# A change to a kernel

A Trainium2 kernel in Tile. Each change is traced through the code before it is run; then its result is given, and at the end why.

## The inputs

From the reference program:

~~~python
D_MODEL = 1024
BATCH = 1
SEQ = 512
DEPTH = 1
MEM_LEN = 256
HG_HEADS = 4
HG_KEY_DIM = 128
HG_VAL_DIM = 128
HG_KW = HG_HEADS * HG_KEY_DIM
HG_VW = HG_HEADS * HG_VAL_DIM
HG_CHUNK = 64
ATT_Q_HEADS = 8
ATT_KV_HEADS = 2
ATT_GROUP = ATT_Q_HEADS // ATT_KV_HEADS
ATT_HEAD_DIM = 64
ATT_QW = ATT_Q_HEADS * ATT_HEAD_DIM
ATT_KVW = ATT_KV_HEADS * ATT_HEAD_DIM
WINDOW = 128
ATT_BLOCK = 128
ROPE_THETA = 500000.0
ROT_DIM = ATT_HEAD_DIM // 4
MEM_HEADS = 4
MEM_HEAD_DIM = D_MODEL // MEM_HEADS
D_FF = 2816
CONV_WIDTH = 3
NORM_EPS = 1e-6
IN_SPLITS = (HG_KW, HG_KW, HG_KW, HG_VW, HG_VW, ATT_QW, ATT_KVW, ATT_KVW, D_MODEL, D_MODEL)
IN_COLS = sum(IN_SPLITS)
SPLIT_IDX = [int(c) for c in np.cumsum(IN_SPLITS)[:-1]]
CHUNK = 64
Q_BLOCK = 128
EPS = 1e-6
MLA_HEADS = 8
MLA_NOPE = 64
MLA_ROPE = 32
MLA_V = 64
MLA_Q_RANK = 384
MLA_KV_RANK = 256
ROPE_BASE = 10000.0
MLA_WIDTH = MLA_HEADS * MLA_V
DSA_HEADS = 8
DSA_HEAD_DIM = 64
DSA_WIDTH = DSA_HEADS * DSA_HEAD_DIM
def setup_inputs(seed=0):
    out = dict(first_inputs(seed))
    for name, value in second_inputs(seed + 1).items():
        if name != "x":
            out[name + "_2"] = value
    return out
def setup_inputs(seed=0):
    import zlib
    import numpy as np
    out = dict(_drawn_inputs(seed))
    spreads = {}
    factors = {'norm_mix': 4.625,
     'lower_bounds': 3.299,
     'hg_norm': 6.87,
     'attn_sink': 8.0,
     'norm_mem': 8.0,
     'norm_mem_kv': 8.0,
     'norm_ffn': 3.68,
     'conv_b': 8.0,
     'final_norm': 2.766,
     'norm_g_2': 4.432,
     'g_q_lat_2': 8.0,
     'g_kv_lat_2': 8.0}
    for name, (base, spread) in spreads.items():
        noise = np.random.default_rng([zlib.crc32(name.encode()), seed]).standard_normal(out[name].shape)
        drawn = base * np.exp(spread * noise) if base else spread * noise
        out[name] = __import__('jax').numpy.asarray(drawn.astype(out[name].dtype))
    for name, factor in factors.items():
        out[name] = (out[name] * factor).astype(out[name].dtype)
    return out
~~~

## The kernel

This version passes the check below. Parts that the changes do not touch are left out, as marked.

~~~python
from contextlib import ExitStack
import ml_dtypes
import numpy as np
import concourse.bass as bass
import concourse.bacc as _bacc
import concourse.tile as tile
from concourse import mybir
from concourse import mybir as _mybir
from concourse import tile as _tile
from concourse.bass_utils import run_bass_kernel_spmd as _run
F32 = mybir.dt.float32
F32R = mybir.dt.float32r
BF = mybir.dt.bfloat16
U8 = mybir.dt.uint8
I32 = mybir.dt.int32
AF = mybir.ActivationFunctionType
ALU = mybir.AluOpType
AX = mybir.AxisListType
PSUM = bass.MemoryType.PSUM
DRAM = bass.MemoryType.DRAM
P = 128
S = 512
NB = 4
NEG = -1.0e30
GONE = -3.0e38
T5_STEPS = (8, 12, 16, 23, 32, 46, 64, 91)
def _vec_layout():
    names = [("norm_mix", 8), ("norm_mem", 8), ("norm_mem_kv", 8), ("norm_ffn", 8),
             ("final_norm", 8), ("norm_g_2", 8), ("final_g_2", 8), ("g_q_lat_2", 3),
             ("g_kv_lat_2", 2), ("hg_norm", 4), ("lower_bounds", 16), ("conv_w", 66),
             ("conv_b", 22)]
    off, o = {}, 0
    for n, c in names:
        off[n] = (o, c)
        o += c
    return off, o
VOFF, VCOLS = _vec_layout()
def _ap(t, off, dims):
    return bass.AP(tensor=t.tensor, offset=t.offset + off,
                   ap=[list(t.ap[0])] + [list(d) for d in dims])
class _Norm:
    def __init__(self, k, nt, gain, width, count, name, gain_sq=None):
        self.k, self.nt, self.gain, self.count, self.width = k, nt, gain, count, width
        self.XH = k.big(nt, width, F32R, name + "H")
        self.XL = k.big(nt, width, F32R, name + "L")
        self.gain_sq = gain_sq
        self.acc = [k.nrm.tile([P, S], F32, name=name + f"ssq{i}", tag="ssq")
                    for i in range(2 if gain_sq is not None else 1)]
        self.name = name
    def feed(self, d, h, dve=False):
        k, nc = self.k, self.k.nc
        w = self.width
        xh, xl = self.XH(d), self.XL(d)
        nc.scalar.activation(xh, h, AF.Copy, scale=self.gain[:, d:d + 1])
        nc.vector.scalar_tensor_tensor(xl, h, self.gain[:, d:d + 1], xh.bitcast(F32),
                                       op0=ALU.mult, op1=ALU.subtract)
        for i, a in enumerate(self.acc):
            s = 1.0 if i == 0 else self.gain_sq[:, d:d + 1]
            if d == 0:
                nc.scalar.activation(a[:, :w], h, AF.Square, scale=s)
            else:
                sq = k.small("sq")
                if dve:
                    nc.vector.tensor_tensor(sq[:, :w], h, h, op=ALU.mult)
                else:
                    nc.scalar.activation(sq[:, :w], h, AF.Square, scale=s)
                nc.gpsimd.tensor_tensor(a[:, :w], a[:, :w], sq[:, :w], op=ALU.add)
    def finish(self):
        k, nc = self.k, self.k.nc
        nb = self.width // P
        pt = k.pt.tile([P, S], F32, name="pst", tag="t")
# ... lines 72 to 75 left out
        ms = k.tiny.tile([P, 4], F32, name="ms", tag="ms")
        nc.vector.tensor_scalar(ms[:, :nb], pt[:, :nb], 1.0 / self.count, k.eps,
                                op0=ALU.mult, op1=ALU.add)
        rT = k.nrm.tile([P, 4], F32, name=self.name + "rT", tag="rT", bufs=4)
        nc.gpsimd.tensor_tensor(rT[:, :nb], ms[:, :nb], k.mhalf[:, :nb], op=ALU.pow)
        self.r1 = rT
        if len(self.acc) > 1:
            m2 = k.tiny.tile([P, 4], F32, name="ms2", tag="ms")
            sq = k.tiny.tile([P, 4], F32, name="rsq", tag="ms")
# ... lines 85 to 88 left out
            r2 = k.tiny.tile([P, 4], F32, name="r2", tag="ms")
            nc.gpsimd.tensor_tensor(r2, m2, k.mhalf[:, :4], op=ALU.pow)
            rT2 = k.nrm.tile([P, 4], F32, name=self.name + "rTT", tag="rT", bufs=4)
# ... lines 92 to 94 left out
    def bcast(self, rT=None):
        k, nc = self.k, self.k.nc
        rT = self.rT if rT is None else rT
        nb = self.width // P
        pb = k.pt.tile([P, S], F32, name="pbc", tag="t")
        for b in range(nb):
            nc.tensor.transpose(pb[:, b * P:(b + 1) * P],
                                rT[:, b:b + 1].to_broadcast([P, P]), k.ident)
        rbc = k.nrm.tile([P, S], F32, name=self.name + "rbc", tag="rbc", bufs=2)
        nc.scalar.copy(rbc[:, :self.width], pb[:, :self.width])
        return rbc
class _Kernel:
    eps = 1e-6
    def __init__(self, ctx, tc, a):
        self.tc, self.nc, self.a = tc, tc.nc, a
        pool = lambda n, b, **kw: ctx.enter_context(tc.tile_pool(name=n, bufs=b, **kw))
# ... lines 111 to 122 left out
    def big(self, nt, width, dt, name):
        per = 2048 // width
        ts = [self.s8.tile([P, per, width], dt, name=f"{name}{i}", tag="s8")
              for i in range(-(-nt // per))]
        f = lambda d: ts[d // per][:, d % per, :]
        f.tiles = ts
        return f
    def small(self, name, dt=F32):
        return self.s2.tile([P, S], dt, name=name, tag="s2")
    def consts(self):
        nc, a = self.nc, self.a
        c = lambda n, s, dt: self.const.tile(s, dt, name=n)
# ... lines 135 to 149 left out
    def late_consts(self):
        nc, a = self.nc, self.a
        c = lambda n, s, dt: self.const.tile(s, dt, name=n)
        self.ident = c("ident", [P, P], F32)
        nc.sync.dma_start(self.ident, a["c_ident"])
        self.identb = c("identb", [P, P], BF)
        nc.sync.dma_start(self.identb, a["c_identb"])
        self.pens = c("pens", [P, 3, P], BF)
        nc.sync.dma_start(self.pens, a["c_pens"])
        self.sink = c("sinkb", [P, 8], F32)
        nc.sync.dma_start(self.sink, a["sink"].partition_broadcast(P))
    def level_masks(self):
        nc = self.nc
        self.masks = self.const.tile([P, 7, P], U8, name="masks")
        mk = self.s8.tile([P, 7, P], F32, name="masksf", tag="s8")
        nc.sync.dma_start(mk, self.a["c_masks"])
        nc.gpsimd.tensor_copy(self.masks, mk)
    def new_h(self):
        self.h = self.big(8, S, F32, "h")
    def load_h(self, src):
        self.new_h()
        for d in range(8):
            self.nc.sync.dma_start(self.h(d), src[d])
    def preload(self, src):
        raw = self.wr.tile([P, 1024], F32, name="wraw", tag="wr")
        self.nc.sync.dma_start(raw, self.a[src[0]][src[1]])
        self.raw[src] = raw
    def vec(self, n):
        o, c = VOFF[n]
        return self.vecs[:, o:o + c]
    def slab(self, src):
        if src in self.ready:
            return self.ready.pop(src)
        nc = self.nc
        if src not in self.raw:
            self.preload(src)
        raw = self.raw.pop(src)
        H = self.wh.tile([P, 1024], F32R, name="wH", tag="wh")
        nc.scalar.copy(H, raw)
        L = self.wh.tile([P, 1024], F32R, name="wL", tag="wl")
        nc.vector.tensor_tensor(L, raw, H.bitcast(F32), op=ALU.subtract)
        return H, L
    def mm3(self, out, AH, AL, BH, BL, start, stop):
        mm = self.nc.tensor.matmul
        mm(out, lhsT=AH, rhs=BH, start=start, stop=False)
        mm(out, lhsT=AH, rhs=BL, start=False, stop=False)
        mm(out, lhsT=AL, rhs=BH, start=False, stop=stop)
    def proj_f(self, src, XH, XL, width=S, nk=8):
        H, L = self.slab(src)
        ps = self.pm.tile([P, S], F32, name="mm", tag="mm")
        for kt in range(nk):
            c = slice(kt * P, (kt + 1) * P)
            self.mm3(ps[:, :width], H[:, c], L[:, c], XH(kt), XL(kt), kt == 0, kt == nk - 1)
        return ps
    def lead(self, N, srcs):
        ps = []
        for i, src in enumerate(srcs):
            ps.append(self.proj_f(src, N.XH, N.XL))
            if i == 0:
                N.finish()
            elif i == 1:
                rbc = N.bcast()
        return ps, rbc
    def proj_t(self, srcs, XH, XL, evac, nblk=NB):
        sl = [self.slab(s) for s in srcs]
        nk = 4 * len(srcs)
        for half in range(nblk // 2):
            ps = self.pm.tile([P, 2, 256], F32, name="mmt", tag="mm")
            for b in range(2):
                t = slice((half * 2 + b) * P, (half * 2 + b + 1) * P)
                for kt in range(nk):
                    H, L = sl[kt // 4]
# ... lines 222 to 226 left out
    def split(self, H, L, x):
        self.nc.scalar.copy(H, x)
        self.nc.vector.tensor_tensor(L, x, H.bitcast(F32), op=ALU.subtract)
    def interleave(self, main, sides):
        main = list(main)
        n = len(main)
        sides = [list(s) for s in sides]
        pos = [0] * len(sides)
        for i, m in enumerate(main):
            m()
            for j, s in enumerate(sides):
                lim = (i + 1) * len(s) // n
                while pos[j] < lim:
                    s[pos[j]]()
                    pos[j] += 1
    @staticmethod
    def pipeline(units):
        steps = []
        n = len(units)
        for i in range(n + 2):
            def f(i=i):
                if i < n:
                    units[i][0]()
                if 0 <= i - 1 < n:
                    units[i - 1][1]()
                if 0 <= i - 2 < n:
                    units[i - 2][2]()
                    if units[i - 2][3] is not None:
                        units[i - 2][3]()
            steps.append(f)
        return steps
    def exps(self, st, src, w, nm, scale=1.0):
        st["pe"] = self.small("pexp")
        st["den"] = self.tiny.tile([P, 1], F32, name="den", tag="den")
        self.nc.scalar.activation(st["pe"][:, :w], src, AF.Exp, bias=nm, scale=scale,
                                  accum_out=st["den"])
    def probs(self, st, w, dst):
        nc = self.nc
        rec = self.tiny.tile([P, 1], F32, name="rec", tag="rec")
        nc.vector.reciprocal(rec, st["den"])
        pn = self.small("pn")
        nc.vector.tensor_scalar(pn[:, :w], st["pe"][:, :w], rec, None, op0=ALU.mult)
        pt = self.pt.tile([P, 4, P], F32, name="ptr", tag="t")
        for b in range(w // P):
            nc.tensor.transpose(pt[:, b, :], pn[:, b * P:(b + 1) * P], self.ident)
        nc.scalar.copy(dst, pt[:, 0:w // P, :])
    def negmax(self, src):
        nm = self.tiny.tile([P, 1], F32, name="nm", tag="nm")
        self.nc.vector.tensor_reduce(nm, src, axis=AX.X, op=ALU.max, negate=True)
        return nm
    def lower_bounds(self):
        nc = self.nc
        lb = self.vec("lower_bounds").rearrange("p (d l c) -> p d l c", d=2, l=2)
        t = lambda n: self.const.tile([P, 2, 4], F32, name=n)
# ... lines 281 to 294 left out
    def rope_tables(self):
        nc, a = self.nc, self.a
        t = lambda n, dt=F32: self.const.tile([P, NB, 8], dt, name=n)
        posi = self.const.tile([P, NB], I32, name="posi")
        nc.scalar.dma_start(posi, a["positions"].rearrange("o (n p) -> p (o n)", p=P))
        invf = self.const.tile([P, 8], F32, name="invf")
        nc.scalar.dma_start(invf, a["c_invf"].partition_broadcast(P))
        pos = self.const.tile([P, NB], F32, name="posf")
# ... lines 303 to 324 left out
    def gla_prep(self, z):
# ... lines 326 to 332 left out
        tot = self.s8.tile([P, 2048], F32, name="tot", tag="s8")
        qk = self.s8.tile([P, 2, 1024], F32, name="qk", tag="s8")
# ... lines 335 to 339 left out
        QQ, KK = qk[:, 0], qk[:, 1]
# ... lines 341 to 346 left out
        A = self.s8.tile([P, 4, S], F32, name="glaA", tag="s8")
        return dict(tot=tot, QQ=QQ, KK=KK, q=q, ks=zf, A=A)
    def gla_level(self, g, l):
# ... lines 350 to 352 left out
        QQ, KK, A, tot = g["QQ"], g["KK"], g["A"], g["tot"]
        sel = lambda t: _ap(t, 0, [[2 * hh, nb // 2], [S + hh, 2], [1, hh]])
        diag = _ap(A, 0, [[640, 4], [1, P]])
        v3 = lambda t: t.rearrange("p (a b c) -> p a b c", b=2, c=hh)
        if l <= 6:
            kc = self.small("glkc")
            nc.scalar.copy(v3(kc), sel(KK))
            self.gla_keys(g, l, sel)
            ps = self.ps.tile([P, 4, P], F32, name="glS", tag="s")
# ... lines 362 to 365 left out
            if l == 0:
                nc.scalar.copy(diag, ps)
                pd = self.ps.tile([P, 4, P], F32, name="glD", tag="s")
# ... lines 369 to 378 left out
        elif l == 7:
            ps = self.ps.tile([P, 4, P], F32, name="glS7", tag="s")
# ... lines 381 to 389 left out
        else:
            for half in range(2):
                ps = self.ps.tile([P, 2, 256], F32, name="glS8", tag="s")
# ... lines 393 to 398 left out
    def gla_keys(self, g, l, sel):
        nb = S >> l
        base = 2048 - (2048 >> l)
        tot, KK = g["tot"], g["KK"]
        tk = _ap(tot, base + nb + 1, [[2, nb // 2], [-(nb + 1), 2], [0, 1 << l]])
        self.nc.gpsimd.tensor_tensor(sel(KK), sel(KK), tk, op=ALU.mult)
    def gla_queries(self, g, l, sel):
        nc = self.nc
        nb = S >> l
        base = 2048 - (2048 >> l)
        tot, QQ = g["tot"], g["QQ"]
        tq = _ap(tot, base + 1, [[2, nb // 2], [nb - 1, 2], [0, 1 << l]])
        nc.vector.tensor_tensor(sel(QQ), sel(QQ), tq, op=ALU.mult)
        nxt = base + 2 * nb
        nc.vector.tensor_tensor(tot[:, nxt:nxt + nb], _ap(tot, base, [[2, nb]]),
                                _ap(tot, base + 1, [[2, nb]]), op=ALU.mult)
    def gla_out(self, g, h, vR, orec, pst):
        nc = self.nc
        po = self.pt.tile([P, S], F32, name="glO", tag="t")
# ... lines 418 to 423 left out
        pst = self.pt.tile([P, S], F32, name="glst", tag="t")
# ... lines 425 to 427 left out
        ms = self.tiny.tile([P, 4], F32, name="oms", tag="ms")
        nc.vector.tensor_scalar(ms, pst[:, :4], 1.0 / 128, self.eps, op0=ALU.mult, op1=ALU.add)
        rT = self.tiny.tile([P, 4], F32, name="orT", tag="ms")
        nc.gpsimd.tensor_tensor(rT, ms, self.mhalf[:, :4], op=ALU.pow)
        return rT
    def gla_gate(self, h, rT, orec, G, RH, RL):
        nc = self.nc
        pb = self.pt.tile([P, S], F32, name="obc", tag="t")
        for b in range(4):
            nc.tensor.transpose(pb[:, b * P:(b + 1) * P], rT[:, b:b + 1].to_broadcast([P, P]),
                                self.ident)
        og = self.small("og")
        nc.vector.tensor_tensor(og, orec[:, h, :], G[:, h, :], op=ALU.mult)
        o2 = self.small("og2")
        nc.vector.tensor_tensor(o2, og, pb, op=ALU.mult)
        self.split(RH[:, h, :], RL[:, h, :], o2)
    def silu_from(self, out, z, gain=None):
        nc = self.nc
        th = self.small("sth")
        nc.scalar.activation(th, z, AF.Tanh, scale=0.5)
        t2 = self.small("st2")
        nc.vector.scalar_tensor_tensor(t2, th, 1.0, z, op0=ALU.add, op1=ALU.mult)
        if gain is None:
            nc.vector.tensor_scalar(out, t2, 0.5, None, op0=ALU.mult)
        else:
            nc.vector.tensor_scalar(out, t2, 0.5, gain, op0=ALU.mult, op1=ALU.mult)
    def gate(self, out, ps, rbc):
        nc = self.nc
        z = self.small("gz")
        nc.vector.tensor_tensor(z, ps, rbc, op=ALU.mult)
        th = self.small("gth")
        nc.scalar.activation(th, z, AF.Tanh, scale=0.5)
        nc.scalar.activation(out, th, AF.Copy, scale=0.5, bias=0.5)
# ... lines 461 to 474 left out
    def win_unit(self, n, j, kv, st, after):
# ... lines 476 to 481 left out
        def scores():
            s = u["s"] = self.ps.tile([P, S], F32, name="wS", tag="s")
            nc.tensor.matmul(s[:, :w], lhsT=st["qF"][r, j, n * P:(n + 1) * P],
                             rhs=st["kF"][r, lo:hi + 1, :], start=True, stop=False)
            if n > 0:
                nc.tensor.matmul(s[:, 0:P], lhsT=self.identb, rhs=self.pens[:, 0, :],
                                 start=False, stop=n == NB - 1)
            if n < NB - 1:
                nc.tensor.matmul(s[:, w - P:w], lhsT=self.identb, rhs=self.pens[:, 1, :],
                                 start=False, stop=True)
            c = 2 * j + kv
            nc.vector.tensor_copy(s[:, w:w + 1], self.sink[:, c:c + 1])
        def exps():
            s = u["s"]
            self.exps(u, s[:, :w + 1], w + 1, self.negmax(s[:, :w + 1]))
        def probs():
            if j == 0 and kv == 0:
                st["PT"] = [self.s8.tile([P, 4, 4, P], F32, name=f"wPT{i}", tag="s8")
                            for i in range(2)]
            self.probs(u, w, st["PT"][kv][:, 0:nb, j, :])
        return scores, exps, probs, after
    def win_out(self, n, PTs, vA, OH, OL):
        nc = self.nc
        lo, hi = max(0, n - 1), min(NB - 1, n + 1)
        o = self.pt.tile([P, 4, P], F32, name="wO", tag="t")
        for b in range(hi - lo + 1):
            for kv in range(2):
                nc.tensor.matmul(o[64 * kv:64 * kv + 64], lhsT=vA[:, lo + b, kv * 64:kv * 64 + 64],
                                 rhs=PTs[kv][:, b, :, :], start=b == 0, stop=b == hi - lo)
        c = slice(n * P, (n + 1) * P)
        self.split(OH[:, :, c], OL[:, :, c], o)
    def mixers(self):
        nc, a = self.nc, self.a
        N = _Norm(self, 8, self.vec("norm_mix"), S, 1024, "n1")
# ... lines 516 to 521 left out
        for i in range(3):
            ps0.append(self.pm.tile([P, S], F32, name="mm", tag="mm"))
        XH, XL = N.XH, N.XL
# ... lines 525 to 534 left out
        def fproj(i):
            return self.proj_f(("w1f", i), XH, XL)
        def evz(h, i):
            def f():
                ps = fproj(3 * h + i) if h else ps0[i]
                if i == 0:
                    zs[h] = self.s8.tile([P, 4, S], F32, name="zh", tag="s8")
                    nc.vector.scalar_tensor_tensor(zs[h][:, 0, :], ps, 0.5 * 128 ** -0.5, rbc,
                                                   op0=ALU.mult, op1=ALU.mult)
                else:
                    nc.vector.tensor_tensor(zs[h][:, i, :], ps, rbc, op=ALU.mult)
            return f
        gl = {}
        st = {}
        def ir_chunk(ch):
            def f():
                if ch == 0:
                    st["vR"] = self.s8.tile([P, NB, S], F32, name="vR", tag="s8")
                vR = st["vR"]
                self.proj_t([("w1t", 2 * ch), ("w1t", 2 * ch + 1)], XH, XL,
                            lambda b, ps: nc.scalar.activation(
                                vR[:, b, ch * 256:(ch + 1) * 256], ps, AF.Copy,
                                scale=rT[:, b:b + 1]))
            return f
        def kv_chunk():
            st["kA"] = self.s8.tile([P, NB, S], F32, name="kvA", tag="s8")
            kA = st["kA"]
            self.proj_t([("w1t", 4), ("w1t", 5)], XH, XL,
                        lambda b, ps: nc.scalar.activation(kA[:, b, 0:256], ps, AF.Copy,
                                                           scale=rT[:, b:b + 1]))
        def qa_chunk(ch):
            def f():
                if ch == 0:
                    st["qA"] = self.s8.tile([P, NB, S], F32, name="qA", tag="s8")
                qA = st["qA"]
                self.proj_t([("w1t", 6 + 2 * ch), ("w1t", 7 + 2 * ch)], XH, XL,
                            lambda b, ps: nc.scalar.activation(
                                qA[:, b, ch * 256:(ch + 1) * 256], ps, AF.Copy,
                                scale=rT[:, b:b + 1]))
            return f
        def gr_tile(h):
            def f():
                if h == 0:
                    st["G"] = self.s8.tile([P, 4, S], F32, name="G", tag="s8")
                ps = fproj(12 + h)
                z = self.small("gr")
                nc.vector.tensor_tensor(z, ps, rbc, op=ALU.mult)
                self.silu_from(st["G"][:, h, :], z, self.vec("hg_norm")[:, h:h + 1])
            return f
        self.sg = {}
        def gate_tile(i, d):
            def f():
                e = d * 2 + i
                if e % 4 == 0:
                    st["sg"] = self.s8.tile([P, 4, S], F32, name="sg", tag="s8")
                o = self.sg[i, d] = st["sg"][:, e % 4, :]
                self.gate(o, fproj(16 + 8 * i + d), rbc)
            return f
        def gla_steps(h):
            def prep():
                if h == 0:
                    st["orec"] = self.s8.tile([P, 4, S], F32, name="orec", tag="s8")
                self.gla_h = h
                gl[h] = self.gla_prep(zs[h])
            steps = [prep]
            for l in range(9):
                steps.append(lambda l=l: self.gla_level(gl[h], l))
            return steps
        def gla_tail(h):
            def out():
                gl["r", h] = self.gla_out(gl[h], h, st["vR"], st["orec"], None)
            def gate():
                if h == 0:
                    st["RH"] = self.s8.tile([P, 4, S], F32R, name="RH", tag="s8")
                    st["RL"] = self.s8.tile([P, 4, S], F32R, name="RL", tag="s8")
                self.gla_gate(h, gl["r", h], st["orec"], st["G"], st["RH"], st["RL"])
            return [out, gate]
        def att_prep():
# ... lines 613 to 616 left out
            qF = self.s8.tile([P, 4, S], F32, name="qF", tag="s8")
            kF = kA[:, :, 256:384]
            pt = self.pt.tile([P, 4, P], F32, name="ptk", tag="t")
# ... lines 620 to 622 left out
            for j in range(4):
                pt = self.pt.tile([P, 4, P], F32, name="ptq", tag="t")
# ... lines 625 to 629 left out
            st["OH"] = self.s8.tile([P, 4, S], F32R, name="OH", tag="s8")
            st["OL"] = self.s8.tile([P, 4, S], F32R, name="OL", tag="s8")
        def win_units(n):
            after = lambda: self.win_out(n, st["PT"], st["kA"][:, :, 128:256], st["OH"], st["OL"])
            return [self.win_unit(n, j, kv, st, after if j == 3 and kv == 1 else None)
                    for j in range(4) for kv in range(2)]
        hd = lambda h: [evz(h, i) for i in range(3)]
        for f in hd(0):
            f()
        win = [att_prep] + self.pipeline([u for n in range(4) for u in win_units(n)])
        self.interleave([kv_chunk, qa_chunk(0), qa_chunk(1)], [gla_steps(0)])
        self.interleave([ir_chunk(0), ir_chunk(1)] + hd(1), [win[:len(win) // 2]])
        self.interleave(hd(2) + hd(3), [win[len(win) // 2:], gla_tail(0)[:1] + gla_steps(1)])
        gates = [gate_tile(i, d) for d in range(8) for i in range(2)]
        self.interleave([gr_tile(h) for h in range(4)] + gates[:4],
                        [gla_tail(1)[:1] + gla_steps(2) + gla_tail(2)[:1],
                         [gla_tail(h)[1] for h in range(2)]])
        self.interleave(gates[4:8], [gla_steps(3) + gla_tail(3)[:1], gla_tail(2)[1:]])
        gla_tail(3)[1]()
        self.RH, self.RL, self.OH, self.OL = st["RH"], st["RL"], st["OH"], st["OL"]
# ... lines 650 to 652 left out
    def merge_tile(self, d, src, gsrc, N, rbc):
# ... lines 654 to 662 left out
        H, L = self.slab(src)
        pr = self.pm.tile([P, S], F32, name="mmr", tag="mm")
        pa = self.pm.tile([P, S], F32, name="mma", tag="mm")
# ... lines 666 to 677 left out
    def residual(self, src, XH, XL, feed, extra={}):
        for d in range(8):
            if d in extra:
                extra[d]()
            ps = self.proj_f((src, d), XH, XL)
            self.nc.vector.tensor_tensor(self.h(d), self.h(d), ps, op=ALU.add)
            feed(d, self.h(d))
    def mem_kv(self):
        nc, a = self.nc, self.a
        st = {}
        def load():
            mT = self.big(8, 256, F32, "memT")
            nc.sync.dma_start(mT.tiles[0], a["memT"])
            N = st["N"] = _Norm(self, 8, self.vec("norm_mem_kv"), 256, 1024, "nm")
            for d in range(8):
                N.feed(d, mT(d))
        def finish():
            st["N"].finish()
            st["rbc"] = st["N"].bcast()
            self.kM = self.s8.tile([P, 8, 256], F32, name="kM", tag="s8")
            self.vM = self.s8.tile([P, 2, 1024], F32, name="vM", tag="s8")
        def ktile(i):
            def f():
                N = st["N"]
                ps = self.proj_f(("wmk", i), N.XH, N.XL, width=256)
                nc.vector.tensor_tensor(self.kM[:, i, :], ps[:, :256], st["rbc"][:, :256],
                                        op=ALU.mult)
            return f
        def vchunk(ch):
            def f():
                N = st["N"]
                self.proj_t([("wmv", 2 * ch), ("wmv", 2 * ch + 1)], N.XH, N.XL,
                            lambda b, ps: nc.scalar.activation(
                                self.vM[:, b, ch * 256:(ch + 1) * 256], ps, AF.Copy,
                                scale=N.rT[:, b:b + 1]), nblk=2)
            return f
        return load, finish, [ktile(i) for i in range(8)] + [vchunk(c) for c in range(4)]
    def mem_unit(self, h, n, qM, OH, OL):
        nc = self.nc
        u = {}
        def scores():
            s = u["s"] = self.ps.tile([P, S], F32, name="mS", tag="s")
            for c in range(2):
                nc.tensor.matmul(s[:, :256], lhsT=qM(2 * h + c)[:, n * P:(n + 1) * P],
                                 rhs=self.kM[:, 2 * h + c, :], start=c == 0, stop=c == 1)
        def exps():
            s = u["s"]
            self.exps(u, s[:, :256], 256, self.negmax(s[:, :256]))
        def probs():
            if n == 0:
                self.mPT = self.s8.tile([P, 4, S], F32, name="mPT", tag="s8")
            self.probs(u, 256, self.mPT[:, 0:2, n * P:(n + 1) * P])
        def out():
            for c in range(2):
                o = self.pt.tile([P, S], F32, name="mO", tag="t")
                for mb in range(2):
                    nc.tensor.matmul(o, lhsT=self.vM[:, mb, h * 256 + c * P:h * 256 + (c + 1) * P],
                                     rhs=self.mPT[:, mb, :], start=mb == 0, stop=mb == 1)
                self.split(OH(2 * h + c), OL(2 * h + c), o)
        return scores, exps, probs, out if n == NB - 1 else None
    def memory(self, N):
# ... lines 739 to 741 left out
        OH, OL = self.big(8, S, F32R, "mOH"), self.big(8, S, F32R, "mOL")
        def qtile(i):
            def f():
                ps = (p0, p1)[i] if i < 2 else self.proj_f(("wmq", i), N.XH, N.XL)
                nc.vector.scalar_tensor_tensor(qM(i), ps, 0.0625, rbc, op0=ALU.mult, op1=ALU.mult)
            return f
# ... lines 748 to 751 left out
        for h in range(1, 4):
            self.interleave([qtile(2 * h), qtile(2 * h + 1)], [units[4 * h - 4:4 * h]])
        for f in units[12:]:
            f()
# ... lines 756 to 758 left out
    def ffn(self, N):
# ... lines 760 to 763 left out
        gpad = self.s8.tile([P, 3, S + 4], F32, name="gpad", tag="s8")
        nc.vector.memset(gpad[:, :, 0:1], 0.0)
        nc.vector.memset(gpad[:, :, S + 1:S + 2], 0.0)
        gg = self.const.tile([P, 8], F32, name="gg")
        nc.vector.tensor_tensor(gg, self.vec("final_norm"), self.vec("norm_g_2"), op=ALU.mult)
        self.hs = self.dram.tile([8, P, S], F32, name="hs")
        slab = 0
        for lo, hi in ((0, 12), (12, 22)):
            nk = hi - lo
            AH, AL = self.big(nk, S, F32R, "ffH"), self.big(nk, S, F32R, "ffL")
# ... lines 774 to 778 left out
            for d in range(8):
                ps = self.pm.tile([P, S], F32, name="mmd", tag="mm")
                for kt in range(nk):
                    e = (d * nk + kt) % 8
                    if e == 0:
                        H, L = self.slab(("wdn", slab))
# ... lines 785 to 811 left out
    def bias_table(self):
        nc, a = self.nc, self.a
        oh = self.s8.tile([P, 2048], F32, name="oh", tag="s8")
        nc.sync.dma_start(oh[:32, 0:640], a["c_onehot"])
        nc.sync.dma_start(oh[:32, 640:648], a["rel_bias"])
        line = self.dram.tile([8, 640], F32, name="line")
        for c0, c1 in ((0, 512), (512, 640)):
            p = self.pt.tile([P, S], F32, name="pline", tag="t")
            nc.tensor.matmul(p[:8, :c1 - c0], lhsT=oh[:32, 640:648], rhs=oh[:32, c0:c1],
                             start=True, stop=True)
            nc.scalar.copy(oh[:8, 1024 + c0:1024 + c1], p[:8, :c1 - c0])
        nc.sync.dma_start(line, oh[:8, 1024:1664])
        self.lines = self.dram.tile([P, 8, 640], F32, name="lines")
        nc.sync.dma_start(self.lines, bass.AP(tensor=line.tensor, offset=line.offset,
                                              ap=[[0, P], [640, 8], [1, 640]]))
    def bias_half(self, half):
        BT = self.s8.tile([P, 4, S], F32, name="BT", tag="s8")
        off = self.lines.offset + half * 4 * 640 + 127
        self.nc.sync.dma_start(BT, bass.AP(tensor=self.lines.tensor, offset=off,
                                           ap=[[8 * 640 - 1, P], [640, 4], [1, S]]))
        return BT
    def index_scores(self, n, qS, kI, wI, work):
        nc = self.nc
        w = (n + 1) * P
        for h in range(8):
            s = self.ps.tile([P, S], F32, name="iS", tag="s")
            q = qS[h % 4 // 2][0:96, 2 * (h % 2) + h // 4, n * P:w]
            nc.tensor.matmul(s[:, :w], lhsT=q, rhs=kI[:, 0:w], start=True, stop=True)
            rl = self.small("irl")
            nc.scalar.activation(rl[:, :w], s[:, :w], AF.Relu)
            if h == 0:
                nc.vector.tensor_scalar(work[:, :w], rl[:, :w], wI[:, n, h:h + 1], None,
                                        op0=ALU.mult)
            else:
                nc.vector.scalar_tensor_tensor(work[:, :w], rl[:, :w], wI[:, n, h:h + 1],
                                               work[:, :w], op0=ALU.mult, op1=ALU.add)
        nc.vector.memset(work[0:64, w - 64:w], NEG)
    def topk_round(self, work, w):
        nc = self.nc
        m8 = self.tiny.tile([P, 8], F32, name="m8", tag="m8")
        nc.vector.max(out=m8, in_=work[:, :w])
        nc.vector.match_replace(out=work[:, :w], in_to_replace=m8, in_values=work[:, :w],
                                imm_value=GONE)
    def mla_unit(self, h, n, st, after):
# ... lines 856 to 858 left out
        def scores():
            s = u["s"] = self.ps.tile([P, S], F32, name="aS", tag="s")
            qT, kT = (st[f"{k}T{h // 4}"][:, h % 4, :] for k in "qk")
            nc.tensor.matmul(s[:, :w], lhsT=qT[:, n * P:w], rhs=kT[:, :w], start=True, stop=False)
            nc.tensor.matmul(s[:, n * P:w], lhsT=self.identb, rhs=self.pens[:, 2, :],
                             start=False, stop=True)
        def exps():
            s = u["s"]
            self.exps(u, s[:, :w], w, self.negmax(s[:, :w]))
        def probs():
            if n == 0:
                st["PT", h % 2] = self.s8.tile([P, 4, S], F32, name="aPT", tag="s8")
            self.probs(u, w, st["PT", h % 2][:, 0:n + 1, n * P:w])
        return scores, exps, probs, after
    def dsa_unit(self, h, n, st, after):
# ... lines 874 to 876 left out
        def scores():
            if h % 4 == 0 and n == 0:
                st["BT"] = self.bias_half(h // 4)
            s = u["s"] = self.ps.tile([P, S], F32, name="dS", tag="s")
            r = slice(64 * (h % 2), 64 * (h % 2) + 64)
            nc.tensor.matmul(s[:, :w], lhsT=st["qB"][r, h // 2, n * P:w],
                             rhs=st["kB"][r, h // 2, :w], start=True, stop=False)
            nc.tensor.matmul(s[:, :w], lhsT=self.identb, rhs=st["pen"][n], start=False, stop=True)
            u["BT"] = st["BT"]
        def exps():
            lg = self.small("lg")
            nm = self.tiny.tile([P, 1], F32, name="dnm", tag="nm")
            nc.vector.tensor_tensor_reduce(lg[:, :w], u["s"][:, :w],
                                           u["BT"][:, h % 4, 384 - P * n:S], -1.0,
                                           3.0e38, ALU.add, ALU.min, nm)
            self.exps(u, lg[:, :w], w, nm, scale=-1.0)
        def probs():
            if n == 0:
                st["PT", h % 2] = self.s8.tile([P, 4, S], F32, name="dPT", tag="s8")
            self.probs(u, w, st["PT", h % 2][:, 0:n + 1, n * P:w])
        return scores, exps, probs, after
    def pair_out(self, PTs, v, p, gate, OH, OL):
        nc = self.nc
        o = self.pt.tile([P, S], F32, name="pO", tag="t")
        for b in range(NB):
            for i in range(2):
                h = 2 * p + i
                nc.tensor.matmul(o[64 * i:64 * i + 64, b * P:S], lhsT=v[:, b, h * 64:h * 64 + 64],
                                 rhs=PTs[i][:, b, b * P:S], start=b == 0, stop=b == NB - 1)
        og = self.small("pg")
        nc.vector.tensor_tensor(og, o, gate, op=ALU.mult)
        self.split(OH[:, p, :], OL[:, p, :], og)
    def block2(self, N):
        nc, a = self.nc, self.a
        first, rbc = self.lead(N, [("w2f", i) for i in range(3)])
        rT = N.rT
        XH, XL = N.XH, N.XL
        st = {}
        s8 = lambda n, shape=(P, 4, S), dt=F32: self.s8.tile(list(shape), dt, name=n, tag="s8")
        fproj = lambda i: self.proj_f(("w2f", i), XH, XL)
        t2 = s8("t2")
        tabs, misc, kpe = t2[:, 0:2, :], t2[:, 2, :], t2[:, 3, :]
        nc.sync.dma_start(tabs, a["c_tabs"])
        wk = s8("wk", (P, 2048))
        wI = wk[:, 2016:2048].rearrange("p (n h) -> p n h", n=NB)
        work, pen, o, ob = {}, {0: self.pens[:, 2, :]}, 0, 2304
        wkb = wk.bitcast(BF)
        for n in (1, 2, 3):
            w = (n + 1) * P
            work[n], pen[n] = wk[:, o:o + w], wkb[:, ob:ob + w]
            o, ob = o + w, ob + w
        qIH, qIL = s8("qIH", dt=F32R), s8("qIL", dt=F32R)
        for i in range(2):
            z = self.small("qi")
            nc.vector.tensor_tensor(z, first[i], rbc, op=ALU.mult)
            self.split(qIH[:, i, :], qIL[:, i, :], z)
        nc.vector.tensor_tensor(misc, first[2], rbc, op=ALU.mult)
        kI = qIH[0:96, 2, :]
        for i in range(3):
            nc.scalar.copy(kI[32 * i:32 * i + 32], misc[64:96])
        nc.vector.tensor_tensor(kI[64:96], misc[64:96], kI[64:96].bitcast(F32), op=ALU.subtract)
        qS = [s8(f"qS{i}", dt=F32R) for i in range(2)]
        for i in range(4):
            for r, x in enumerate((qIH, qIL, qIH)):
                nc.sync.dma_start(qS[i // 2][32 * r:32 * r + 32, 2 * (i % 2):2 * (i % 2) + 2, :]
                                  .bitcast(F32), x[32 * i:32 * i + 32, 0:2, :].bitcast(F32))
        pt = self.pt.tile([P, 4, P], F32, name="ptw", tag="t")
        for b in range(NB):
            nc.tensor.transpose(pt[:, b, :], misc[:, b * P:(b + 1) * P], self.ident)
        nc.scalar.activation(wI, pt[:, :, 96:104], AF.Copy, scale=0.0625)
        def rope_keys():
            kt1, kt2 = self.small("kt1"), self.small("kt2")
            nc.vector.tensor_tensor(kt1[0:64], misc[0:64], tabs[0:64, 1, :], op=ALU.mult)
            nc.scalar.copy(kt2[0:32], kt1[32:64])
            nc.vector.tensor_tensor(kpe[0:32], kt1[0:32], kt2[0:32], op=ALU.add)
            for i in range(1, 4):
                nc.sync.dma_start(kpe[32 * i:32 * i + 32], kpe[0:32])
        def topk_steps(n):
            w = (n + 1) * P
            def fin():
                nc.vector.tensor_scalar(pen[n], work[n], -2.0e38, NEG, op0=ALU.is_gt, op1=ALU.mult)
            return ([lambda: self.index_scores(n, qS, kI, wI, work[n])]
                    + [lambda: self.topk_round(work[n], w) for _ in range(16)] + [fin])
        NQ = _Norm(self, 3, self.vec("g_q_lat_2"), S, 384, "nq")
        NK = _Norm(self, 2, self.vec("g_kv_lat_2"), S, 256, "nk")
        def lat(i):
            def f():
                ps = fproj(3 + i)
                z = self.small("lat")
                nc.vector.tensor_tensor(z, ps, rbc, op=ALU.mult)
                if i < 3:
                    NQ.feed(i, z)
                else:
                    NK.feed(i - 3, z)
            return f
        def lat_norm(which):
            def f():
                if which == 0:
                    NQ.finish()
                    qbc = NQ.bcast()
                    st["tabq"] = s8("tabq")
                    for e in range(2):
                        nc.vector.scalar_tensor_tensor(st["tabq"][:, e, :], tabs[:, e, :],
                                                       float(96 ** -0.5), qbc,
                                                       op0=ALU.mult, op1=ALU.mult)
                else:
                    NK.finish()
                    st["kbc"] = NK.bcast()
            return f
        def wuq(g):
            def f():
                H, L = self.slab(("wuq", g))
                for e in range(8):
                    idx = g * 8 + e
                    h, kt = divmod(idx, 3)
                    if kt == 0:
                        st["uq"] = self.pm.tile([P, S], F32, name="mmq", tag="mm")
                        if h % 4 == 0:
                            st["qT%d" % (h // 4)] = s8(f"qT{h}")
                    c = slice(e * P, (e + 1) * P)
                    self.mm3(st["uq"], H[:, c], L[:, c], NQ.XH(kt), NQ.XL(kt), kt == 0, kt == 2)
                    if kt == 2:
                        nc.vector.tensor_tensor(st["qT%d" % (h // 4)][:, h % 4, :], st["uq"],
                                                st["tabq"][:, h % 2, :], op=ALU.mult)
            return f
        def wuk():
            H, L = self.slab(("wuk", 0))
            for i in range(2):
                st["kT%d" % i] = s8(f"kT{i}")
            for p in range(4):
                ps = self.pm.tile([P, S], F32, name="mmk", tag="mm")
# ... lines 1008 to 1017 left out
        def wuv():
            H, L = self.slab(("wuv", 0))
            st["vL"] = s8("vL")
            for b in range(NB):
                t = slice(b * P, (b + 1) * P)
                ps = self.pm.tile([P, S], F32, name="mmv", tag="mm")
                for kt in range(2):
                    c = slice(kt * S, (kt + 1) * S)
                    self.mm3(ps, NK.XH(kt)[:, t], NK.XL(kt)[:, t], H[:, c], L[:, c],
                             kt == 0, kt == 1)
                nc.scalar.activation(st["vL"][:, b, :], ps, AF.Copy, scale=NK.rT[:, b:b + 1])
        def ftile(i, key, j, fn):
            def f():
                if j == 0:
                    st[key] = s8(key)
                fn(st[key][:, j, :], fproj(i))
            return f
        def scaled(s):
            def f(out, ps):
                nc.vector.scalar_tensor_tensor(out, ps, s, rbc, op0=ALU.mult, op1=ALU.mult)
            return f
        def silu(out, ps):
            z = self.small("z2")
            nc.vector.tensor_tensor(z, ps, rbc, op=ALU.mult)
            self.silu_from(out, z)
        def vb_chunk(ch):
            def f():
                if ch == 0:
                    st["vB"] = s8("vB")
                self.proj_t([("w2t", 2 * ch), ("w2t", 2 * ch + 1)], XH, XL,
                            lambda b, ps: nc.scalar.activation(
                                st["vB"][:, b, ch * 256:(ch + 1) * 256], ps, AF.Copy,
                                scale=rT[:, b:b + 1]))
            return f
        def att_units(kind):
            unit = self.mla_unit if kind == "a" else self.dsa_unit
            oh, ol = f"{kind}OH", f"{kind}OL"
            def after(p):
                if p == 0:
                    st[oh] = s8(oh, dt=F32R)
                    st[ol] = s8(ol, dt=F32R)
                self.pair_out([st["PT", 0], st["PT", 1]], st["vL" if kind == "a" else "vB"],
                              p, st["zA" if kind == "a" else "zB"][:, p, :], st[oh], st[ol])
            return [unit(h, n, st, (lambda p=h // 2: after(p)) if h % 2 and n == 3 else None)
                    for h in range(8) for n in range(NB)]
        def gate_tile(i, d):
            def f():
                e = d * 2 + i
                if e % 4 == 0:
                    st["sg"] = s8("sg")
                o = self.sg[i, d] = st["sg"][:, e % 4, :]
                self.gate(o, fproj(24 + 8 * i + d), rbc)
            return f
        side = topk_steps(1) + topk_steps(2) + topk_steps(3)
        za = [ftile(8 + i, "zA", i, silu) for i in range(4)]
        main = [lat(i) for i in range(4)] + [lat_norm(0), lat(4), za[0], lat_norm(1), rope_keys]
        main += [wuq(g) for g in range(3)] + [wuk, wuv] + za[1:]
        self.interleave(main, [side])
        st["pen"] = pen
        self.bias_table()
        att = self.pipeline(att_units("a") + att_units("b"))
        for f in att[:16]:
            f()
        main = [ftile(12 + i, "qB", i, scaled(0.125)) for i in range(4)]
        main += [ftile(16 + i, "kB", i, scaled(1.0)) for i in range(4)]
        main += [vb_chunk(0), vb_chunk(1)]
        self.interleave(main, [att[16:32]])
        self.sg = {}
        gates = [gate_tile(i, d) for d in range(8) for i in range(2)]
        main = [ftile(20 + i, "zB", i, silu) for i in range(4)] + gates[:8]
        self.interleave(main, [att[32:]])
        self.load_h(self.hs)
        r1bc = N.bcast(N.r1)
        for d in range(8):
            nc.vector.scalar_tensor_tensor(self.h(d), self.h(d),
                                           self.vec("final_norm")[:, d:d + 1], r1bc,
                                           op0=ALU.mult, op1=ALU.mult)
        self.RH, self.RL, self.OH, self.OL = st["aOH"], st["aOL"], st["bOH"], st["bOL"]
        self.MH, self.ML = self.big(8, S, F32R, "M2H"), self.big(8, S, F32R, "M2L")
        for d in range(8):
            self.merge_tile(d, ("wbr2", d), ("w2f", 24), N, rbc)
        acc = self.nrm.tile([P, S], F32, name="fssq", tag="ssq")
        NF = _Norm.__new__(_Norm)
        NF.k, NF.nt, NF.count, NF.width, NF.acc, NF.name = self, 8, 1024, S, [acc], "nf"
        def feed(d, h):
            if d == 0:
                nc.scalar.activation(acc, h, AF.Square)
            else:
                sq = self.small("sq")
                nc.scalar.activation(sq, h, AF.Square)
                nc.gpsimd.tensor_tensor(acc, acc, sq, op=ALU.add)
        self.residual("wout2", self.MH, self.ML, feed)
        NF.finish()
        fbc = NF.bcast()
        for d in range(8):
            o = self.small("out")
            nc.vector.scalar_tensor_tensor(o, self.h(d), self.vec("final_g_2")[:, d:d + 1], fbc,
                                           op0=ALU.mult, op1=ALU.mult)
            nc.sync.dma_start(a["out_0"][d], o)
    def run(self):
        a = self.a
        self.mixers()
        load, finish, kv = self.mem_kv()
        load()
        N2 = _Norm(self, 8, self.vec("norm_mem"), S, 1024, "n2")
        self.load_h(a["xT"])
        self.residual("wmix", self.MH, self.ML, N2.feed, {2: finish})
        for f in kv:
            f()
        N3 = self.memory(N2)
        N4 = self.ffn(N3)
        self.block2(N4)
def _ftiles(w):
    k, n = w.shape
    return np.ascontiguousarray(
        w.reshape(k // P, P, n // P, P).transpose(2, 1, 0, 3)).reshape(n // P, P, k)
def _ttiles(w):
    k, n = w.shape
    return np.ascontiguousarray(
        w.reshape(k // 512, 4, P, n // 256, 256).transpose(3, 0, 2, 1, 4)).reshape(-1, P, 1024)
def _flat(w):
    k, n = w.shape
    s = w.reshape(k // P, P, n // P, P).transpose(2, 0, 1, 3).reshape(-1, 8, P, P)
    return np.ascontiguousarray(s.transpose(0, 2, 1, 3)).reshape(-1, P, 1024)
# ... lines 1142 to 1170 left out
def _layout(i):
    g = lambda n: np.asarray(i[n])
    cols = lambda v: v.reshape(-1, P).T
    f = {}
    f["xT"] = np.ascontiguousarray(g("x")[0].T).reshape(8, P, S)
# ... lines 1176 to 1209 left out
    for h in range(8):
        nope, pe = uq[:, h, :64], uq[:, h, 64:]
        sw = np.concatenate([pe[:, 16:], pe[:, :16]], 1)
        t += [nope, pe, sw] if h % 2 == 0 else [pe, sw, nope]
    f["wuq"] = _flat(np.concatenate(t, 1))
    ukv = g("w_ukv_2")[0].reshape(256, 8, 128)
    f["wuk"] = _flat(np.ascontiguousarray(ukv[:, :, :64]).reshape(256, 512))
    f["wuv"] = np.ascontiguousarray(
        ukv[:, :, 64:].reshape(2, P, 512).transpose(1, 0, 2)).reshape(1, P, 1024)
    f["wbr2"] = _ftiles(np.concatenate([g("w_o_a_2")[0], g("w_o_b_2")[0]], 0))
# ... lines 1220 to 1223 left out
def kernel(**inputs):
    arrays = _layout(inputs)
    nc = _bacc.Bacc("TRN2", target_bir_lowering=False, num_devices=1)
    aps = {n: nc.dram_tensor(n + "_dram", v.shape, _mybir.dt.from_np(v.dtype),
                             kind="ExternalInput").ap() for n, v in arrays.items()}
    aps["out_0"] = nc.dram_tensor("out_0_dram", (8, P, S), F32, kind="ExternalOutput").ap()
    with _tile.TileContext(nc) as tc:
        with ExitStack() as ctx:
            _Kernel(ctx, tc, aps).run()
    r = _run(nc, [{n + "_dram": v for n, v in arrays.items()}], core_ids=[0])
    out = r.results[0]["out_0_dram"].reshape(1024, S)
    return np.ascontiguousarray(out.T)[None]
~~~

## The check

Each version is built for the chip and then run in the instruction-level simulator with its race detector on. The run must end, and the outputs must be finite and agree with the reference within bounds. A version can fail by a data race, a semaphore race, a deadlock, NaN or inf, wrong values, a read of memory that it has not written, or a refusal by the build. The simulator fills memory that was never written with NaN and refuses most reads of bytes that still belong to an earlier tile. Tile gives a tile its slot at its first write; tiles of one tag take their slots in the order in which the code first writes them, while other ready work may be reordered; a deadlock over slots is found when the kernel is built. The race detector takes semaphore waits and drains, with what follows from them, as order. Queue order serves between TensorE's matmuls and transposes, except in the row-tile case below; on another engine it does not order a compute instruction's write after an earlier compute instruction's read, whatever the distance. It also counts as data races, when nothing orders them, two engines on one PSUM bank and 32-partition quadrant, reads included; two matmuls from different row tiles of one tiling mode into one bank and quadrant; and two Pool instructions in which different Q7 cores both read or both write the same 16 partitions, the cores being counted from each operand's start partition. A wait on an engine's compute instruction covers its earlier compute instructions. Most reads of SBUF or PSUM bytes last written under another tensor's name are refused, padding included.

## Change 1, to the kernel above

~~~diff
--- before.py
+++ after.py
@@ -955,8 +955,7 @@
             w = (n + 1) * P
             def fin():
                 nc.vector.tensor_scalar(pen[n], work[n], -2.0e38, NEG, op0=ALU.is_gt, op1=ALU.mult)
-            return ([lambda: self.index_scores(n, qS, kI, wI, work[n])]
-                    + [lambda: self.topk_round(work[n], w) for _ in range(16)] + [fin])
+            return [lambda: self.topk_round(work[n], w) for _ in range(16)] + [fin]
         NQ = _Norm(self, 3, self.vec("g_q_lat_2"), S, 384, "nq")
         NK = _Norm(self, 2, self.vec("g_kv_lat_2"), S, 256, "nk")
         def lat(i):
@@ -1068,20 +1067,20 @@
                 o = self.sg[i, d] = st["sg"][:, e % 4, :]
                 self.gate(o, fproj(24 + 8 * i + d), rbc)
             return f
-        side = topk_steps(1) + topk_steps(2) + topk_steps(3)
+        topk = topk_steps(1) + topk_steps(2) + topk_steps(3)
+        score = [lambda n=n: self.index_scores(n, qS, kI, wI, work[n]) for n in (1, 2, 3)]
         za = [ftile(8 + i, "zA", i, silu) for i in range(4)]
         main = [lat(i) for i in range(4)] + [lat_norm(0), lat(4), za[0], lat_norm(1), rope_keys]
         main += [wuq(g) for g in range(3)] + [wuk, wuv] + za[1:]
-        self.interleave(main, [side])
+        self.interleave(main, [score, topk[:16]])
         st["pen"] = pen
         self.bias_table()
         att = self.pipeline(att_units("a") + att_units("b"))
-        for f in att[:16]:
-            f()
+        self.interleave(att[:16], [topk[16:24]])
         main = [ftile(12 + i, "qB", i, scaled(0.125)) for i in range(4)]
         main += [ftile(16 + i, "kB", i, scaled(1.0)) for i in range(4)]
         main += [vb_chunk(0), vb_chunk(1)]
-        self.interleave(main, [att[16:32]])
+        self.interleave(main, [att[16:32], topk[24:]])
         self.sg = {}
         gates = [gate_tile(i, d) for d in range(8) for i in range(2)]
         main = [ftile(20 + i, "zB", i, silu) for i in range(4)] + gates[:8]
~~~

### Trace

1. The diff, in order.
 - `topk_steps(n)` drops its leading `index_scores` lambda and returns 16 rounds plus `fin`. It touches `work[n]` and `pen[n]`, both inside `wk` (tag s8).
 - `side` becomes `topk` (51 entries), and a new list `score` holds three `index_scores` calls.
 - The first interleave now takes the two sides `[score, topk[:16]]`.
 - `att[:16]` is interleaved with `topk[16:24]`.
 - `att[16:32]` is interleaved with `topk[24:]` as a second side.
 - No new tiles, tags or shapes appear; only the positions of PSUM tag `s`, `s2`, `tiny` and Vector work move.

2. Regions of `wk`. The loop starts at `o = 0`, `ob = 2304`. `work[1]` is words 0:256, `work[2]` 256:640 and `work[3]` 640:1152. In bf16 elements, `pen[1]` is 2304:2560, `pen[2]` 2560:2944 and `pen[3]` 2944:3456, so in words 1152:1728. `wI` is 2016:2048. Nothing overlaps, so moving one n against another cannot clobber data.

3. Closures. `score = [lambda n=n: ...]` binds n by default argument, giving 1, 2, 3. `topk_steps(n)` binds n and `w` by call. The loop `for n in (1, 2, 3)` over `work` runs earlier and does not matter. Each lambda acts on its proper slice.

4. Slot lifetimes in s8. Does delaying `index_scores(3)` keep `qS` and `qIH` alive too long? `main` has 9 + 3 + 2 + 3 = 17 entries. Formerly the third `index_scores` was side entry 36 of 54, run after i = 12 at the earliest by `(i+1)*54//17 > 36`: i = 11 gives 648//17 = 38, so after i = 11. Now it runs at i = 16.
 Live at i = 13 are N's XH and XL (4), `wk`, `qIH`, `qS` (2), NK (2), `zA`, `qT` (2), `kT` (2) and `vL`: 16. At i = 10 the count is 4 + 5 + NQ 2 + NK 2 + `zA` + `tabq` + `qT` 2 = 17.
 The pool's `bufs` is in the lines left out. In the unchanged late phase, the printed lines keep N 4, `wk`, `qB`, `kB`, `vB`, `aOH`, `aOL`, two PT, `BT`, `zB`, `bOH`, `bOL` and two `sg` together: 18. The passing kernel therefore already needs 18, and 17 fits.

5. The lifetime of `wk` itself is set by `st["pen"]`, which the last `dsa_unit` scores read. Moving the rounds later does not extend it.

6. Order inside the first interleave. For each i, `interleave` runs `m()` and then each side up to `lim = (i + 1) * len(s) // n`, with every side counted separately. For `score`, len 3 and n 17:
 - i = 0: 3//17 = 0.
 - i = 4: 15//17 = 0.
 - i = 5: 18//17 = 1, so `index_scores(1)`.
 - i = 11: 36//17 = 2, so `index_scores(2)`.
 - i = 16: 51//17 = 3, so `index_scores(3)`.
 For `topk[:16]`, len 16:
 - i = 0: 16//17 = 0.
 - i = 1: 32//17 = 1, so the first round on `work[1]`.
 - i = 2: 48//17 = 2.
 - i = 3: 64//17 = 3.
 - i = 4: 80//17 = 4.
 - i = 5: 96//17 = 5.
 - i = 16: 272//17 = 16.
 Is some round on `work[1]` traced before the scores that fill it? Yes: four rounds, after `lat(1)`, `lat(2)`, `lat(3)` and `lat_norm(0)`. `index_scores(1)` is traced only after `lat(4)`.

7. Does anything else write `work[1]` earlier? The round does `nc.vector.max(out=m8, in_=work[:, :w])` with w = 256, so it reads words 0:256 of `wk`. Before that point the printed writes into `wk` are the `wI` activation, `nc.scalar.activation(wI, pt[:, :, 96:104], ...)`, into words 2016:2048, and nothing more. The writers of `work[n]` are `index_scores` (`tensor_scalar` at h = 0, `scalar_tensor_tensor` at each later h, the memset of NEG) and `match_replace`. `pen[n]` is written only by `fin`. No memset of `wk` is printed, and of block2's lines between the creation of `wk` and the interleave only some inside `wuk`, which is main entry i = 12, are left out.
 The first `max` thus reads 256 words per partition that nobody has written under the name `wk`.

8. Could the scheduler save this by moving `index_scores(1)` ahead? Dependencies follow traced order. The later write of `work[1]` at h = 0 comes after the traced reads, so it must wait for them as a write after a read. The read cannot see it on any schedule. The slot taken at the `wI` write holds either never-written NaN or bytes of an earlier s8 tile; either way the access is a refused or unwritten read.

9. Consequence if the read went through: `index_scores(1)` at i = 5 overwrites `work[1]`, erasing the four replacements. Only 12 of the 16 rounds then act on real scores, so `fin(1)` would mark 96 entries instead of 128. The penalty for block n = 1 would be wrong. That is a second, later fault.

10. The remaining hunks. `interleave(att[:16], [topk[16:24]])` yields 8 entries over 16 steps, one every second step: `fin(1)`, then 7 rounds of n = 2. All follow `index_scores(2)`, traced at i = 11 of the earlier interleave. `topk[24:]` has 27 entries over 10 main steps: 9 rounds and `fin(2)`, then 16 rounds and `fin(3)`. The last step gives 27. The DSA scores begin in `att[32:]`, so `pen[2]` and `pen[3]` are written before they are read. `m8` tiles and the Vector operands stay as they were. The new neighbours on Vector, such as the `negmax` reductions, touch `ps` and `tiny` tiles and share no bytes with `wk`.

11. Weighing. Slots, aliasing and the later penalty order close. The four early rounds on `work[1]` do not: the first, after main step i = 1, reads words 0:256 of `wk` before any writer, on every schedule. The short count of rounds would show only afterwards as wrong values. The expected first failure is a read of memory never written or still another tile's.

Verdict before the run: it reads memory that it has not written, or goes out of bounds (chance of passing: 2 in 100).

### Result

The version read memory that it had not written, or went out of bounds.

~~~text
RuntimeError: Attempt to read data for sbuf tensor wk_7798 (id: 1101) accessed memory that's uninitialized
~~~

## Trying a fix

Steps 6 and 7 found it: `wk_7798` (id 1101) is `wk`, whose `work[1]` `max` reads before `index_scores(1)`. The message gives no word range. A repair must trace `score[0]` before `topk[0]`; one shared side list guarantees that, while the later rounds already follow their scores.

~~~diff
--- before.py
+++ after.py
@@ -1073,5 +1073,5 @@
         main = [lat(i) for i in range(4)] + [lat_norm(0), lat(4), za[0], lat_norm(1), rope_keys]
         main += [wuq(g) for g in range(3)] + [wuk, wuv] + za[1:]
-        self.interleave(main, [score, topk[:16]])
+        self.interleave(main, [score[:1] + topk[:16], score[1:]])
         st["pen"] = pen
         self.bias_table()
~~~

The first side has 17 entries over 17 steps: `index_scores(1)` at i = 0, then sixteen rounds. The second places `index_scores(2)` at i = 8 and `index_scores(3)` at i = 16, before `topk[16:]` starts. `qS` and `qIH` live as long as in the traced version, 17 s8 tiles against 18 later. The left-out `bufs` values for tags `s`, `s2` and `m8` are the remaining risk, a small one, since no new tile is added. Chance of passing: 91 in 100.

The patched version passed the check.

The run confirms that `work[1]` is filled before its rounds; the patched version was not run on a chip. The patch cures the fault: `index_scores(1)` heads its sixteen rounds again, as before the change. All rounds stay at the places that the change gave them: round k on `work[1]`, counted from 1, still follows main step i = k, and `topk[16:]` is untouched. Only score calls move, `index_scores(1)` from i = 5 to i = 0 and `index_scores(2)` from i = 11 to i = 8; the cure does not need the second move, since the rounds on `work[2]` are traced after this interleave.

## Why change 1 failed

Most reads of unwritten bytes are refused, and this `max` is one of them: the rule comes from the check and the message. The message names no instruction, but in the printed lines only the rounds traced before `index_scores(1)` read words of `wk` that nothing has written, and the first `max` is the earliest of these reads. Before the change, `index_scores` led the same list as its rounds. By the code, a chip would be harmed too (not run): four rounds work on stale bytes, `index_scores(1)` overwrites their marks, and 12 rounds select 96 entries instead of 128.

The trace in hindsight. The forecast before the first run was right. Step 6 decided it by running both side lists by hand, and steps 7 and 8 closed it by listing the writers of `wk` and the traced order. Step 4 is false where it says "after i = 12 at the earliest": entry 36 of the old side list first runs after i = 11, because 11*54//17 = 34 and 12*54//17 = 38, as the same step then states. Its slot argument leans on the left-out pool size but compares it with 18 live tiles in printed code. The message says that the bytes were uninitialized, where step 8 left open whether they were never written at all or were left by an earlier tile. The second fault of step 9, lost rounds, was never shown by a run alone; it is absent from the patched version, where each score call precedes all its rounds.

To carry over. When a producer is moved out of its consumers' list into a separate side of a proportional interleave, compute the trip at which each producer runs and the trip of its first consumer. The longer list never starts on a later trip, within one trip the sides run in the order given, and Tile takes its dependencies from that traced order.
